# A change to a kernel

A Trainium2 kernel in raw Bass. Each change is traced through the code before it is run; then its result is given, and at the end why.

## The inputs

From the reference program:

~~~python
D_MODEL = 1024
BATCH = 1
SEQ = 256
DEPTH = 2
HEAD_DIM = 64
N_HEADS = D_MODEL // HEAD_DIM
H_FOX = N_HEADS // 2
H_NSA = N_HEADS - H_FOX
NSA_GROUPS = 2
H_MOBA = N_HEADS
D_FF = -(-(8 * D_MODEL) // (3 * 256)) * 256
ROPE_THETA = 10000.0
RMS_EPS = 1e-6
Q_BLOCK = 128
CMP_STRIDE = 16
CMP_LEN = 2 * CMP_STRIDE
CMP_HIDDEN = 4 * HEAD_DIM
SLC_BLOCK = 64
SLC_TOPN = 16
WINDOW = 512
MOBA_BLOCK = 256
MOBA_TOPK = 3
MOBA_Q_CHUNK = 32
NEG_INF = -1e30
EVEN_SPLITS = (3 * [H_FOX * HEAD_DIM] + [H_FOX] + [H_NSA * HEAD_DIM]
               + 6 * [NSA_GROUPS * HEAD_DIM] + [3 * H_NSA])
EVEN_IN = sum(EVEN_SPLITS)
EVEN_SPLIT_IDX = [int(c) for c in np.cumsum(EVEN_SPLITS)[:-1]]
DEPTH_2 = 1
HGRN_HEADS = 8
HGRN_DK = 128
HGRN_DV = D_MODEL // HGRN_HEADS
HGRN_KEY_WIDTH = HGRN_HEADS * HGRN_DK
HGRN_WIDTH = HGRN_HEADS * HGRN_DV
HGRN_CHUNK = 64
HYENA_WIDTH = D_MODEL
HYENA_SHORT = 3
HYENA_BANDS = 16
HYENA_EMB = 1 + 2 * HYENA_BANDS
HYENA_FILTER_HIDDEN = 64
def setup_inputs(seed=0):
    out = dict(first_inputs(seed))
    for name, value in second_inputs(seed + 1).items():
        if name != "x":
            out[name + "_2"] = value
    return out
def setup_inputs(seed=0):
    import zlib
    import numpy as np
    out = dict(_drawn_inputs(seed))
    spreads = {}
    factors = {'norm_mix_g_2': 8.0,
     'hgrn_lb_logits_2': 8.0,
     'hgrn_norm_g_2': 42.004,
     'hyena_conv_b_2': 28.657,
     'filt_w1_2': 3.328,
     'filt_b1_2': 8.0,
     'filt_freq1_2': 8.0,
     'filt_w2_2': 3.061,
     'filt_b2_2': 8.0,
     'filt_freq2_2': 8.0,
     'filt_w3_2': 3.058,
     'filt_decay_2': 8.0,
     'norm_ffn_g_2': 63.8,
     'norm_final_g_2': 22.893}
    for name, (base, spread) in spreads.items():
        noise = np.random.default_rng([zlib.crc32(name.encode()), seed]).standard_normal(out[name].shape)
        drawn = base * np.exp(spread * noise) if base else spread * noise
        out[name] = __import__('jax').numpy.asarray(drawn.astype(out[name].dtype))
    for name, factor in factors.items():
        out[name] = (out[name] * factor).astype(out[name].dtype)
    return out
~~~

## The kernel

This version passes the check below. Parts that the changes do not touch are left out, as marked.

~~~python
from contextlib import ExitStack
import numpy as np
import concourse.bass as bass
from concourse import mybir
ALU = mybir.AluOpType
ACT = mybir.ActivationFunctionType
F32 = mybir.dt.float32
F32R = mybir.dt.float32r
BF16 = mybir.dt.bfloat16
I32 = mybir.dt.int32
U32 = mybir.dt.uint32
AX_X = mybir.AxisListType.X
P = 128
D = 1024
KC = D // P
T = 256
TT = T // P
HD = 64
# ... lines 19 to 25 left out
NC = T // 16 - 1
# ... lines 27 to 37 left out
for _name, _n in (("fox", N_FOX), ("nsa", N_NSA), ("out0", N_OUT), ("ffn0", N_FFN), ("moba", N_MOBA),
# ... lines 39 to 52 left out
for _name, _n in (("wfg", KC * 40), ("w2k", 2 * HD), ("w2v", 2 * HD), ("pek", 16), ("pev", 16), ("bf", 1),
# ... lines 54 to 67 left out
class Own:
    def __init__(self, eng, sem, i=None, per=0, base=0):
        self.eng, self.sem, self.n, self.i, self.per, self.base = eng, sem, base, i, per, base
    def __call__(self, ins):
        self.n += 1
        ins.then_inc(self.sem, 1)
# ... lines 74 to 76 left out
def build(nc, weights, small, tables, masks, w3, decay, subkeys, gain_row, x, out):
    ctx = ExitStack()
    sems = {}
    def S(stage, what):
        name = f"{stage}_{what}"
        if name not in sems:
            sems[name] = ctx.enter_context(nc.semaphore(name))
        return sems[name]
# ... lines 85 to 102 left out
    ps = ctx.enter_context(nc.psum_tensor("ps", [P, 8, 512], F32))
# ... lines 104 to 119 left out
    hT = carve(KC, T)
# ... lines 121 to 125 left out
    def small_(name, p=P):
        a, n = SMALL[name]
        return sm[0:p, a:a + n]
# ... lines 129 to 139 left out
    YB = ps[:, 4:8, :].rearrange("p a (b t) -> p (a b) t", t=T)
    landed = [S("ring", f"landed{s}") for s in range(RING)]
    ring_used = S("ring", "used")
# ... lines 143 to 162 left out
        for tt in range(TT):
# ... lines 164 to 182 left out
        which, before = RESTS[stream]
        pe.wait_ge(S("split", which), i * per + (before + k + 1))
        return split_index(stream, k) % RING
    def split_project(pe, dst, stream, k, i=0, per=6, pre=None):
        n = slab_split(pe, stream, k, i, per)
        for c in range(KC):
            if pre is not None and c % 2 == 0:
                wait_h_split(pe, pre, c // 2 + 1)
            for t, (a, b) in enumerate(TERMS):
# ... lines 192 to 196 left out
    def split_project_rows(pe, dst, stream, k, i=0, per=6):
        n = slab_split(pe, stream, k, i, per)
        for tt in range(TT):
            for c in range(KC):
                for t, (a, b) in enumerate(TERMS):
# ... lines 202 to 210 left out
    def lead_h_scalar(act, st):
        for c in range(0, KC, 2):
            wait_h(act, st, c + 2)
            act.activation(hsplit[:, 0, c:c + 2, :], hT[:, c:c + 2, :], ACT.Copy).then_inc(S("split", "h_lead"), 1)
    def rest_h_vector(v, st, c):
        v.wait_ge(S("split", "h_lead"), HSPLITS.index(st) * 4 + c // 2 + 1)
        v.tensor_tensor(hsplit[:, 1, c:c + 2, :], hT[:, c:c + 2, :], hsplit[:, 0, c:c + 2, :],
                        ALU.subtract).then_inc(S("split", "h_rest"), 1)
    def wait_h_split(pe, st, steps=4):
# ... lines 220 to 224 left out
    def nth(st, kind=""):
# ... lines 226 to 228 left out
    def wait_h(eng, st, k=KC):
        eng.wait_ge(S("norm", "h"), KC * nth(st, "n") + k)
    def norm_scalar(act, st, src, ready, base, each, bank=7, leads=None, leads_at=3):
# ... lines 232 to 240 left out
    def norm_tensor(pe, st, bank=7):
# ... lines 242 to 246 left out
    def pre_norm_vector(v, st, g):
# ... lines 248 to 250 left out
        for c in range(KC):
            v.scalar_tensor_tensor(hT[:, c, :], xT[:, c, :], gain(g, c), rinv, ALU.mult,
# ... lines 253 to 255 left out
        if st in HSPLITS:
            rest_h_vector(v, st, KC - 2)
    def post_norm_vector(v, st, g, rests=None):
# ... lines 259 to 271 left out
    def split_columns(pe, stream, k, q, bank, i=0, per=6, pre=None):
# ... lines 273 to 275 left out
        for cc in range(2):
            c = 2 * q + cc
            for tt in range(TT):
                for t, (a, b) in enumerate(TERMS_BY_ROW):
# ... lines 280 to 285 left out
    def split_rows_output(pe, stream, k, slot, i=0, per=6, last=False):
        n = slab_split(pe, stream, k, i, per)
        for tt in range(TT):
            for t, (a, b) in enumerate(TERMS_BY_ROW):
# ... lines 290 to 375 left out
        bank = gate_bank(j)
# ... lines 377 to 412 left out
    def rows_norm_scalar(act, st, leads=None):
        steps = S("rows", "scalar")
        for tt in range(TT):
# ... lines 416 to 428 left out
        for c in range(KC):
            if c % 4 == 0:
                pe.wait_ge(S("rows", "scalar"), rows_at(st, 5, 4 + c // 4))
                pe.wait_ge(S("rows", "vector"), rows_at(st, 3, 2 + c // 4))
            for tt in range(TT):
                mm = pe.transpose(YB[:, c, tt * P:(tt + 1) * P], y_rows[:, tt, c * P:(c + 1) * P], eye)
            if c % 2:
                mm.then_inc(S("rows", "tensor"), 1)
    def rows_norm_vector(v, st, g):
        steps = S("rows", "vector")
        v.wait_ge(S("rows", "scalar"), rows_at(st, 5, 3))
        v.reciprocal(row_stats[:, 2, :], row_stats[:, 1, :]).then_inc(steps, 1)
        v.wait_ge(steps, rows_at(st, 3, 1))
        for half in range(2):
            c_ = slice(half * 512, (half + 1) * 512)
            v.tensor_scalar(y_rows[:, 1, c_], YR[:, 1, c_], row_stats[:, 2, 1:2], None, ALU.mult).then_inc(steps, 1)
        for c in range(KC):
            if c % 2 == 0:
                v.wait_ge(S("rows", "tensor"), rows_at(st, TT + KC // 2, TT + c // 2 + 1))
            ins = v.scalar_tensor_tensor(xT[:, c, :], YB[:, c, :], gain(g, c), xT[:, c, :], ALU.mult, ALU.add)
            if c % 2:
                ins.then_inc(S("norm", "x"), 1)
    SEGS = ((1, 0, T), (0, T, P))
    pos[0] = era
    attnT = carve(KC, T)
    y_rows = attnT.rearrange("p (t a) n -> p t (a n)", t=TT)
    qk_raw, qk_turn, qk_tmp = carve(2, T), carve(2, T), carve(2, T)
    vrows = carve(TT, P)
    sc_sb, pr = carve(2, 2, 384), carve(2, 2, 384)
    prT = carve(2, 2, 384)
    top, ntop, total, scale_ = carve(8), carve(8), carve(8), carve(8)
    logit, labs, lexp, lln, lf, csum = (carve(T) for _ in range(6))
    gates = carve(TT, 24)
    shared = pos[0]
    bias_q, bias_k = carve(8, T), carve(8, T)
    pos[0] = shared
    nraw, nrope = carve(4, 2 * T), carve(4, 2 * T)
    vcomp_raw = carve(2, T)
    nv = carve(4, P)
    Xk, Xv = carve(16, 2, NC), carve(16, 2, NC)
    hid, hidT = carve(2, T), carve(4, 32)
    kcT, vcmp = carve(16), carve(HD)
    cs, cp = carve(4, 16), carve(TT, 2, 32)
    ctop, csumc, cscale = carve(4), carve(4), carve(4)
    pcT = carve(T)
    att_end = pos[0]
    causal = table("causal").unsqueeze(1).to_broadcast([P, 2, 384])
    cos2 = table("cos").rearrange("p (a t) -> p a t", a=2)
    sin2 = table("sin").rearrange("p (a t) -> p a t", a=2)
    def scores_tensor(pe, q, k, bank0, bias=None):
        for hh in range(2):
            h_ = slice(HD * hh, HD * hh + HD)
            for tt, c0, keys in SEGS:
                dst = ps[:, bank0 + hh, c0:c0 + keys]
                mm = pe.matmul(dst, q[h_, tt * P:(tt + 1) * P], k[h_, 0:keys], start=True, stop=bias is None)
                if bias is not None:
                    head = bias * 2 + hh
                    mm = pe.matmul(dst, bias_q[0:16, head, tt * P:(tt + 1) * P], bias_k[0:16, head, 0:keys],
                                   start=False, stop=True)
        return mm
    def turn_probs_tensor(pe, br, bank0):
        for hh in range(2):
            for c_out, c_in in ((0, T), (P, 0), (T, P)):
                mm = pe.transpose(ps[:, bank0 + hh, c_out:c_out + P], pr[:, br, hh, c_in:c_in + P], eye)
        return mm
    def values_tensor(pe, br, v0, v1, first, last):
        for hh in range(2):
            h_ = slice(HD * hh, HD * hh + HD)
            pe.matmul(ps[h_, 7, 0:T], v0[:, h_], prT[:, br, hh, 0:T], start=first, stop=False)
            mm = pe.matmul(ps[h_, 7, P:T], v1[:, h_], prT[:, br, hh, T:T + P], start=False, stop=last)
        return mm
    BEFORE = {"fox": 0, "moba": 4}
    def pair_tensor(pe, st, s0, i, u, last, rope):
        n = i * 2 + u
        m = i * 2 + (u + BEFORE[st])
        if rope:
            pe.wait_ge(S("pair", "qk_sb"), m + 1)
            pe.matmul(ps[:, 2, :], table("rot"), qk_raw[:, :, :].rearrange("p a t -> p (a t)"), start=True,
                      stop=True).then_inc(S(st, "turned"), 1)
        project_rows(pe, ps[:, 1, 0:T].rearrange("p (a c) -> p a c", a=TT), s0 + 3 * u + 2, hT, i,
# ... lines 509 to 515 stand in the diff
        pe.wait_ge(S("pair", "probs"), m + 1)
        turn_probs_tensor(pe, 0, 5).then_inc(S("pair", "probsT"), 1)
        pe.wait_ge(S("pair", "v_sb"), m + 1)
        pe.wait_ge(S("pair", "probsT_sb"), m + 1)
        values_tensor(pe, 0, vrows[:, 0, :], vrows[:, 1, :], True, True).then_inc(S("pair", "o"), 1)
    def query_key_tensor(pe, st, s, i):
        project(pe, ps[:, 0, 0:T], s, hT, i, 6)
        project(pe, ps[:, 0, T:2 * T], s + 1, hT, i, 6).then_inc(S("pair", "qk"), 1)
    def query_key_scalar(act, st, n, rope):
        m = n + BEFORE[st]
        act.wait_ge(S("pair", "qk"), m + 1)
        if rope:
            act.activation(qk_raw[:, :, :].rearrange("p a t -> p (a t)"), ps[:, 0, :], ACT.Copy).then_inc(S("pair", "qk_sb"), 1)
        else:
            act.activation(qk_turn[:, 0, :], ps[:, 0, 0:T], ACT.Copy, scale=HD ** -0.5)
            act.activation(qk_turn[:, 1, :], ps[:, 0, T:2 * T], ACT.Copy).then_inc(S("pair", "qk_sb"), 1)
    def exps_scalar(act, br):
        for hh in range(2):
            for g, (tt, c0, keys) in enumerate(SEGS):
                m = (br * 2 + hh) * 2 + g
                ins = act.activation(pr[:, br, hh, c0:c0 + keys], sc_sb[:, br, hh, c0:c0 + keys], ACT.Exp,
                                     bias=ntop[:, m:m + 1], accum_out=total[:, m:m + 1])
        return ins
    def pair_scalar(act, st, i, u, last, rope, chunk0):
        n = i * 2 + u
        m = i * 2 + (u + BEFORE[st])
        act.wait_ge(S("pair", "v"), m + 1)
        act.activation(vrows[:, :, :].rearrange("p a c -> p (a c)"), ps[:, 1, 0:T], ACT.Copy).then_inc(S("pair", "v_sb"), 1)
        act.wait_ge(S("pair", "tops"), m + 1)
        exps_scalar(act, 0).then_inc(S("pair", "exps"), 1)
        if not last:
            query_key_scalar(act, st, n + 1, rope)
        act.wait_ge(S("pair", "o"), m + 1)
        act.activation(attnT[:, bass.ds(n + chunk0, 1), :].rearrange("p a t -> p (a t)"), ps[:, 7, 0:T],
                       ACT.Copy).then_inc(S("pair", "o_sb"), 1)
    def tops_vector(v, own, br, bank0):
        own(v.tensor_tensor(sc_sb[:, br, :, :], ps[:, bank0:bank0 + 2, 0:384], causal, ALU.add))
        m = 4 * br
        for g, (tt, c0, keys) in enumerate(SEGS):
            ins = v.tensor_reduce(top[:, m + g:m + 4:2], sc_sb[:, br, :, c0:c0 + keys], AX_X, ALU.max)
            own(ins)
        return v.tensor_scalar(ntop[:, m:m + 4], top[:, m:m + 4], -1.0, None, ALU.mult)
    def scale_probs_vector(v, br):
        for hh in range(2):
            for g, (tt, c0, keys) in enumerate(SEGS):
                m = (br * 2 + hh) * 2 + g
                p_ = pr[:, br, hh, c0:c0 + keys]
                ins = v.tensor_scalar(p_, p_, scale_[:, m:m + 1], None, ALU.mult)
        return ins
    def pair_vector(v, st, own, i, u, rope):
        n = i * 2 + u
        m = i * 2 + (u + BEFORE[st])
        if rope:
            v.wait_ge(S(st, "turned"), n + 1)
            own(v.tensor_tensor(qk_turn[:, :, :], qk_raw[:, :, :], cos2, ALU.mult))
            own(v.tensor_tensor(qk_tmp[:, :, :], ps[:, 2, :].rearrange("p (a t) -> p a t", a=2), sin2, ALU.mult))
            v.tensor_tensor(qk_turn[:, :, :], qk_turn[:, :, :], qk_tmp[:, :, :], ALU.add).then_inc(S(st, "qk_turn"), 1)
        v.wait_ge(S("pair", "scores"), m + 1)
        tops_vector(v, own, 0, 3).then_inc(S("pair", "tops"), 1)
        v.wait_ge(S("pair", "exps"), m + 1)
        own(v.reciprocal(scale_[:, 0:4], total[:, 0:4]))
        scale_probs_vector(v, 0).then_inc(S("pair", "probs"), 1)
        v.wait_ge(S("pair", "probsT"), m + 1)
        v.tensor_copy(prT[:, 0, :, :], ps[:, 5:7, 0:384]).then_inc(S("pair", "probsT_sb"), 1)
    def fox_tensor(pe, st, pre, s0):
        pe.wait_ge(S("load", "small"), 16)
# ... lines 582 to 600 stand in the diff
        act.wait_ge(S(st, "bias_steps"), 1)
        act.activation(lln[0:16, :], lexp[0:16, :], ACT.Ln).then_inc(S(st, "forget_steps"), 1)
        query_key_scalar(act, st, 0, False)
# ... lines 604 to 609 stand in the diff
        own(v.tensor_scalar(logit[0:16, :], logit[0:16, :], 0.0, None, ALU.min))
        v.wait_ge(S(st, "forget_steps"), 4)
        own(v.tensor_tensor(lf[0:16, :], logit[0:16, :], lln[0:16, :], ALU.subtract))
        own(v.memset(labs[0:16, :], 1.0))
        own(v.tensor_tensor_scan(csum[0:16, :], labs[0:16, :], lf[0:16, :], 0.0, ALU.mult, ALU.add))
        for h in range(8):
            v.tensor_scalar(bias_q[0:16, h, :], csum[0:16, :], table("cmask", 16)[:, 0:1], table("ebot", 16)[:, h:h + 1],
# ... lines 617 to 623 stand in the diff
    def moba_tensor(pe, st, pre, s0):
        wait_h(pe, pre)
        query_key_tensor(pe, st, s0, 0)
        with pe.Fori(0, 3) as i:
            for u in range(2):
                pair_tensor(pe, st, s0, i, u, False, True)
        for u in range(2):
            pair_tensor(pe, st, s0, 3, u, u == 1, True)
    def moba_scalar(act, st):
        query_key_scalar(act, st, 0, True)
        with act.Fori(0, 3) as i:
            for u in range(2):
                pair_scalar(act, st, i, u, False, True, 0)
        for u in range(2):
            pair_scalar(act, st, 3, u, u == 1, True, 0)
    def moba_vector(v, st):
        def turn(i):
            own = Own(v, S(st, "own"), i, 12)
            for u in range(2):
                pair_vector(v, st, own, i, u, True)
            own.end()
        with v.Fori(0, 3) as i:
            turn(i)
        turn(3)
    RAW = (0, "v", 1, 2, 3)
    def nsa_tensor(pe, st, s0):
        def two(bank, s, row):
            project(pe, ps[:, bank, 0:T], s, hT)
            project(pe, ps[:, bank, T:2 * T], s + 1, hT).then_inc(S(st, "raw"), 1)
        def turn(row, bank):
            pe.wait_ge(S(st, "raw_sb"), RAW.index(row) + 1)
            pe.matmul(ps[:, bank, :], table("rot"), nraw[:, row, :], start=True, stop=True).then_inc(S(st, "turned"), 1)
        pe.wait_ge(S("pair", "o_sb"), 4)
        two(0, s0, 0)
        two(1, s0 + 2, "v")
        two(2, s0 + 4, 1)
        turn(0, 6)
        project_rows(pe, ps[:, 3, 0:T].rearrange("p (a c) -> p a c", a=TT), s0 + 6, hT)
        project_rows(pe, ps[:, 3, T:2 * T].rearrange("p (a c) -> p a c", a=TT), s0 + 7, hT).then_inc(S(st, "nv"), 1)
        turn(1, 7)
        two(4, s0 + 8, 2)
        pe.wait_ge(S(st, "rope"), 2)
        two(5, s0 + 10, 3)
        turn(2, 6)
        turn(3, 7)
        for kv, X in ((0, Xk), (1, Xv)):
            pe.wait_ge(S(st, "X"), kv + 1)
            for j in range(16):
                s = s0 + 12 + 4 * kv + j // 4
                if j % 4 == 0:
                    slab_here(pe, s)
                w = slab(s)[:, (j % 4) * T:(j % 4 + 1) * T]
                mm = pe.matmul(ps[0:2 * NC, kv, 0:T], X[:, j, :, :].rearrange("p g c -> p (g c)"), w,
                               start=(j == 0), stop=(j == 15))
                if j % 4 == 0:
                    mm.then_inc(ring_used, 1)
            mm.then_inc(S(st, "hidden"), 1)
        for kv in range(2):
            pe.wait_ge(S(st, "gelu"), kv + 1)
            for kt in range(2):
                c = (kv * 2 + kt) * 32
                mm = pe.transpose(ps[:, 2, c:c + 2 * NC], hid[0:2 * NC, kv, kt * P:(kt + 1) * P], eye[0:2 * NC, 0:2 * NC])
        mm.then_inc(S(st, "hiddenT"), 1)
        pe.wait_ge(S(st, "hiddenT_sb"), 1)
        for g in range(2):
            for kt in range(2):
                pe.matmul(ps[HD * g:HD * g + HD, 3, 0:NC], small_("w2k")[:, kt * HD:(kt + 1) * HD],
                          hidT[:, kt, g * NC:(g + 1) * NC], start=(kt == 0), stop=(kt == 1))
        for g in range(2):
            for kt in range(2):
                mm = pe.matmul(ps[32 * g:32 * g + NC, 3, HD:2 * HD], hidT[:, 2 + kt, g * NC:(g + 1) * NC],
                               small_("w2v")[:, kt * HD:(kt + 1) * HD], start=(kt == 0), stop=(kt == 1))
        mm.then_inc(S(st, "comp"), 1)
        pe.wait_ge(S(st, "comp_sb"), 1)
        pe.wait_ge(S(st, "rope"), 4)
        for j in range(4):
            q = nrope[:, 2 + j // 2, (j % 2) * T:(j % 2 + 1) * T]
            for hh in range(2):
                h_ = slice(HD * hh, HD * hh + HD)
                for g, tt in enumerate((1, 0)):
                    mm = pe.matmul(ps[:, hh, 16 * g:16 * g + NC], q[h_, tt * P:(tt + 1) * P], kcT[h_, 0:NC], start=True, stop=True)
            mm.then_inc(S(st, "cscores"), 1)
            scores_tensor(pe, q, nrope[:, 1, 0:T], 3).then_inc(S(st, "scores"), 1)
            scores_tensor(pe, q, nrope[:, 1, T:2 * T], 5).then_inc(S(st, "scores"), 1)
            pe.wait_ge(S(st, "cprobs"), j + 1)
            for g, tt in enumerate((1, 0)):
                mm = pe.transpose(ps[0:HD, 0, T + tt * P:T + (tt + 1) * P], cp[:, g, :, :].rearrange("p h c -> p (h c)"), eye)
            mm.then_inc(S(st, "cprobsT"), 1)
            for br in range(2):
                pe.wait_ge(S(st, "probs"), 2 * j + br + 1)
                turn_probs_tensor(pe, br, 1 + 2 * br).then_inc(S(st, "probsT"), 1)
            for br in range(2):
                pe.wait_ge(S(st, "probsT_sb"), 2 * j + br + 1)
                if br == 0 and j > 0:
                    pe.wait_ge(S(st, "o_sb"), j)
                values_tensor(pe, br, nv[:, 2 * br, :], nv[:, 2 * br + 1, :], br == 0, False)
            pe.wait_ge(S(st, "cprobsT_sb"), j + 1)
            for hh in range(2):
                mm = pe.matmul(ps[HD * hh:HD * hh + HD, 7, 0:T], vcmp[32 * hh:32 * hh + NC, :],
                               pcT[32 * hh:32 * hh + NC, :], start=False, stop=True)
            mm.then_inc(S(st, "o"), 1)
    def nsa_scalar(act, st):
        def take(row, bank, dst):
            act.wait_ge(S(st, "raw"), RAW.index(row) + 1)
            act.activation(dst, ps[:, bank, :], ACT.Copy).then_inc(S(st, "raw_sb"), 1)
        take(0, 0, nraw[:, 0, :])
        take("v", 1, vcomp_raw[:, :, :].rearrange("p a t -> p (a t)"))
        take(1, 2, nraw[:, 1, :])
        act.wait_ge(S(st, "nv"), 1)
        act.activation(nv[:, :, :].rearrange("p a c -> p (a c)"), ps[:, 3, :], ACT.Copy)
        take(2, 4, nraw[:, 2, :])
        take(3, 5, nraw[:, 3, :])
        for kv in range(2):
            act.wait_ge(S(st, "hidden"), kv + 1)
            act.activation(hid[0:2 * NC, kv, :], ps[0:2 * NC, kv, 0:T], ACT.Gelu_apprx_tanh).then_inc(S(st, "gelu"), 1)
        act.wait_ge(S(st, "comp"), 1)
        act.activation(kcT[:, 0:NC], ps[:, 3, 0:NC], ACT.Copy)
        act.activation(vcmp[0:NC, :], ps[0:NC, 3, HD:2 * HD], ACT.Copy)
        act.activation(vcmp[32:32 + NC, :], ps[32:32 + NC, 3, HD:2 * HD], ACT.Copy).then_inc(S(st, "comp_sb"), 1)
        for j in range(4):
            act.wait_ge(S(st, "ctops"), j + 1)
            act.activation(cs[:, :, 0:NC], cs[:, :, 0:NC], ACT.Exp).then_inc(S(st, "cexps"), 1)
            for br in range(2):
                act.wait_ge(S(st, "tops"), 2 * j + br + 1)
                exps_scalar(act, br).then_inc(S(st, "exps"), 1)
            act.wait_ge(S(st, "cprobsT"), j + 1)
            act.activation(pcT[0:HD, :], ps[0:HD, 0, T:2 * T], ACT.Copy).then_inc(S(st, "cprobsT_sb"), 1)
            act.wait_ge(S(st, "o"), j + 1)
# ... lines 752 to 757 stand in the diff
            si = sin2[:, half:half + 1, :].to_broadcast([P, 2, T])
            y = nrope[:, row, :].rearrange("p (a t) -> p a t", a=2)
            own(v.tensor_tensor(y, nraw[:, row, :].rearrange("p (a t) -> p a t", a=2), co, ALU.mult))
            own(v.tensor_tensor(qk_tmp[:, :, :], ps[:, bank, :].rearrange("p (a t) -> p a t", a=2), si, ALU.mult))
            ins = v.tensor_tensor(y, y, qk_tmp[:, :, :], ALU.add)
            ins.then_inc(S(st, "rope"), 1)
            v.wait_ge(S(st, "rope"), row + 1)
        def unfold(X, src, pe_name):
            for half in range(2):
                for jh in range(2):
                    h_ = slice(HD * half, HD * half + HD)
                    for jj in range(0, 8):
                        j = 8 * jh + jj
                        a = SMALL[pe_name][0] + j
                        ins = v.tensor_scalar(X[h_, j, :, :], strided(src, 2 * j + half, [[T, 2], [16, NC]], HD * half, HD),
                                              sm[h_, a:a + 1], None, ALU.add)
            return ins
        rope(0, 6, 1)
        unfold(Xk, nrope[:, 0, :], "pek").then_inc(S(st, "X"), 1)
        v.wait_ge(S(st, "raw_sb"), RAW.index("v") + 1)
        unfold(Xv, vcomp_raw[:, :, :].rearrange("p a t -> p (a t)"), "pev").then_inc(S(st, "X"), 1)
        rope(1, 7, 1)
        rope(2, 6, 0)
        rope(3, 7, 0)
        v.wait_ge(S(st, "hiddenT"), 1)
        v.tensor_copy(hidT[:, :, 0:2 * NC], ps[:, 2, 0:P].rearrange("p (a c) -> p a c", a=4)[:, :, 0:2 * NC]).then_inc(S(st, "hiddenT_sb"), 1)
        for j in range(4):
            v.wait_ge(S(st, "cscores"), j + 1)
            add_ = table("cmpadd").rearrange("p (a c) -> p a c", a=4)[:, :, 0:NC]
            mul_ = table("cmpmul").rearrange("p (a c) -> p a c", a=4)[:, :, 0:NC]
            c4 = cs[:, :, 0:NC]
            own(v.tensor_tensor(c4.rearrange("p (g h) c -> p g h c", g=2),
                                ps[:, 0:2, 0:32].rearrange("p h (g c) -> p g h c", g=2)[:, :, :, 0:NC],
                                add_.rearrange("p (g h) c -> p g h c", g=2), ALU.add))
            own(v.tensor_reduce(ctop[:, :], c4, AX_X, ALU.max))
            v.tensor_tensor(c4, c4, ctop[:, :].unsqueeze(2).to_broadcast([P, 4, NC]), ALU.subtract).then_inc(S(st, "ctops"), 1)
            for br in range(2):
                v.wait_ge(S(st, "scores"), 2 * j + br + 1)
                tops_vector(v, own, br, 3 + 2 * br).then_inc(S(st, "tops"), 1)
            v.wait_ge(S(st, "cexps"), j + 1)
            own(v.tensor_tensor(c4, c4, mul_, ALU.mult))
            own(v.tensor_reduce(csumc[:, :], c4, AX_X, ALU.add))
            own(v.tensor_scalar(csumc[:, :], csumc[:, :], 1e-30, None, ALU.max))
            own(v.reciprocal(cscale[:, :], csumc[:, :]))
            own(v.tensor_tensor(cscale[:, :].rearrange("p (g h) -> p g h", g=2), cscale[:, :].rearrange("p (g h) -> p g h", g=2),
                                gates[:, :, 2 * j:2 * j + 2], ALU.mult))
            v.tensor_tensor(cp[:, :, :, 0:NC], cs[:, :, 0:NC].rearrange("p (g h) c -> p g h c", g=2),
                            cscale[:, :].rearrange("p (g h) -> p g h", g=2).unsqueeze(3).to_broadcast([P, 2, 2, NC]),
                            ALU.mult).then_inc(S(st, "cprobs"), 1)
            for br in range(2):
                v.wait_ge(S(st, "exps"), 2 * j + br + 1)
                m = scale_[:, 4 * br:4 * br + 4]
                own(v.reciprocal(m, total[:, 4 * br:4 * br + 4]))
                c = 8 * (br + 1) + 2 * j
                own(v.tensor_tensor(m.rearrange("p (h g) -> p g h", g=2), m.rearrange("p (h g) -> p g h", g=2),
                                    gates[:, :, c:c + 2], ALU.mult))
                scale_probs_vector(v, br).then_inc(S(st, "probs"), 1)
            for br in range(2):
                v.wait_ge(S(st, "probsT"), 2 * j + br + 1)
                v.tensor_copy(prT[:, br, :, :], ps[:, 1 + 2 * br:3 + 2 * br, 0:384]).then_inc(S(st, "probsT_sb"), 1)
    pos[0] = era
    w3_sb = carve(2 * D)
    decay_sb = carve(2 * D)
    farg, fk, fred, fhid = carve(T), carve(T), carve(T), carve(T)
    fwin, ftaps = carve(2, 2, 512), carve(2, 2, 512)
    MAGIC = 12582912.0
    TAU1 = 6.28125
    TAU2 = float(np.float32(np.round((2 * np.pi - TAU1) * 2 ** 20) / 2 ** 20))
    TAU3 = float(np.float32(2 * np.pi - TAU1 - TAU2))
    FILTER_BLOCKS = 6
    def filter_bank(j):
        return gate_bank(j)
    def filters_tensor(pe, st, j):
        if j == 0:
            pe.wait_ge(S("load", "filter"), 32)
        if j < 2:
            w, src = (small_("fw1", 33), table("zT", 33)) if j == 0 else (small_("fw2", 64), fhid[0:64, :])
            if j:
                pe.wait_ge(S(st, "hid"), 1)
            pe.matmul(ps[0:64, filter_bank(j), 0:T], w, src, start=True, stop=True).then_inc(S(st, "pre"), 1)
# ... lines 838 to 865 left out
    def filters_vector(v, own, st, j):
        if j < 2:
            v.wait_ge(S(st, "pre"), j + 1)
            fv = small_("fvec", 64)
            ins = v.tensor_scalar(farg[0:64, :], ps[0:64, filter_bank(j), 0:T], fv[:, 2 * j:2 * j + 1],
                                  fv[:, 2 * j + 1:2 * j + 2], ALU.add, ALU.mult)
            ins.then_inc(S(st, "read"), 1)
# ... lines 873 to 879 left out
        elif j < FILTER_BLOCKS:
# ... lines 881 to 888 left out
            ins = v.scalar_tensor_tensor(ftap[:, 1, :], f1, table("tapmask")[:, pt:pt + 1], w1, ALU.mult, ALU.mult)
            ins.then_inc(S(st, "read"), 1)
# ... lines 891 to 917 left out
    def split_eighth(pe, dst, stream, k, c):
# ... lines 919 to 921 left out
        for t, (a, b) in enumerate(TERMS):
# ... lines 923 to 927 left out
    def values_eighth(pe, stream, k, q, c):
# ... lines 929 to 931 left out
        if c % 2 == 0:
            cc, tt = divmod(c // 2, TT)
            for t, (a, b) in enumerate(TERMS_BY_ROW):
# ... lines 935 to 958 left out
        mm = split_eighth(pe, hgrn_input(j), st, k, c)
# ... lines 960 to 1000 left out
    def mix_scalar(act, st, h, l):
# ... lines 1002 to 1008 left out
        for x_ in range(2):
            ins = act.activation(strided(mixed, (l % 2 * 2 + x_) * T, [[2 * size, n], [size, 2], [1, size]]),
                                 strided(qakb, x_ * 2 * T, [[2 * size, n], [T + size, 2], [1, size]]), ACT.Copy)
        ins.then_inc(S(st, "mixed"), 1)
    def hgrn_in0_scalar(act, st, h):
        act.wait_ge(S(st, "in0"), h + 1)
        act.activation(sig_q[:, :], ps[:, 0, 0:T], ACT.Sigmoid)
        act.activation(sig_f[:, 1, :], ps[:, 0, T:2 * T], ACT.Sigmoid)
        act.activation(sig_n[:, 0, :], ps[:, 0, T:2 * T], ACT.Sigmoid, scale=-1.0)
    def hgrn_in1_scalar(act, st, h):
        act.wait_ge(S(st, "in1"), h + 1)
        act.activation(sig_f[:, 0, :], ps[:, 1, 0:T], ACT.Sigmoid)
        act.activation(sig_n[:, 1, :], ps[:, 1, 0:T], ACT.Sigmoid, scale=-1.0).then_inc(S(st, "gates"), 1)
    def hgrn_in2_scalar(act, st, h):
        act.wait_ge(S(st, "in2"), h + 1)
        act.activation(sig_og[:, :], ps[:, 2, 0:T], ACT.Sigmoid)
        act.activation(gate_a[:, h, :], ps[:, 2, T:2 * T], ACT.Sigmoid).then_inc(S(st, "staged"), 1)
# ... lines 1026 to 1077 left out
    def hgrn_gates_vector(v, own, st, h):
        v.wait_ge(S(st, "gates"), h + 1)
# ... lines 1080 to 1090 left out
    def keep_vector(v, st, h, k):
# ... lines 1092 to 1095 left out
        if k == 0:
            ins = v.tensor_tensor(diag, src, eye.unsqueeze(1).to_broadcast([P, 2, P]), ALU.mult)
        else:
            ins = v.copy_predicated(diag, level_masks[:, k - 1, :].unsqueeze(1).to_broadcast([P, 2, P]), src)
        ins.then_inc(S(st, "kept"), 1)
# ... lines 1101 to 1126 left out
    def hgrn_vector(v, own, st):
        pre = Own(v, S(st, "lb"))
        l2 = small_("lbl").rearrange("p (a h) -> p a h", a=2)
# ... lines 1130 to 1152 left out
    def hgrn_norm_vector(v, own, st):
# ... lines 1154 to 1156 left out
        own(v.scalar_tensor_tensor(f(oall), f(oall), small_("hg"), f(merged), ALU.mult, ALU.mult))
# ... lines 1158 to 1176 left out
        mm = split_project(pe, hyena_input(k), "hgrn", N_HGRN + s + k, i, 12)
# ... lines 1178 to 1217 left out
    def hyena_stage_scalar(act, st, n, part):
# ... lines 1219 to 1223 left out
        if part == 2:
            act.activation(gate_b[:, bass.ds(n, 1), :].rearrange("p a t -> p (a t)"), ps[:, 7, T:2 * T],
                           ACT.Sigmoid).then_inc(S(st, "gate_b"), 1)
# ... lines 1227 to 1279 left out
    def hyena_vector(v, st):
        def gates(n, parity):
# ... lines 1282 to 1286 left out
            for q in range(3):
                b_ = sm[:, bass.ds(n + (SMALL["convb"][0] + q * KC), 1)]
                ins = v.tensor_scalar(cv[:, q, :], hy[:, q, 1:T + 1], w(q, 1), b_, ALU.mult, ALU.add)
            own(ins)
            for q in range(3):
                ins = v.scalar_tensor_tensor(cv[:, q, :], hy[:, q, 0:T], w(q, 0), cv[:, q, :], ALU.mult, ALU.add)
            own(ins)
            for q in range(3):
                ins = v.scalar_tensor_tensor(cv[:, q, :], hy[:, q, 2:T + 2], w(q, 2), cv[:, q, :], ALU.mult, ALU.add)
            own(ins)
# ... lines 1297 to 1300 left out
        def tile(n, parity, last):
# ... lines 1302 to 1309 left out
            if not last:
                gates(n + 1, 1 - parity)
# ... lines 1312 to 1316 left out
        gates(0, 0)
# ... lines 1318 to 1431 left out
        for tt in range(TT):
# ... lines 1433 to 1435 left out
        for tt in range(TT):
# ... lines 1437 to 1516 left out
    def hot_vector(v, st, b):
# ... lines 1518 to 1521 left out
        for k in range(4):
            t = 4 * b + k
            ins = v.tensor_scalar(hots[:, b % 2, 0, k, :], ps_iota, picks[:, 0, t:t + 1], picks[:, 2, t:t + 1],
                                  ALU.is_equal, ALU.mult)
        ins.then_inc(S(st, "hot"), 1)
# ... lines 1527 to 1578 left out
        for tt in range(TT):
# ... lines 1580 to 1587 left out
        for tt in range(TT):
# ... lines 1589 to 1591 left out
        for tt in range(TT):
# ... lines 1593 to 1601 left out
        for tt in range(TT):
# ... lines 1603 to 1650 left out
        which, before = RESTS["peer"]
        sp.wait_ge(S("split", which), before + N_PEER - RING + 1)
        load_slab(N_SLABS, bass.AP(gain_row.tensor, gain_row.offset, [[0, P], [1, D]]))
        for tt in range(TT):
# ... lines 1655 to 1658 left out
    def _(pe):
# ... lines 1660 to 1662 left out
        fox_tensor(pe, "fox", "n0", B0["fox"])
# ... lines 1664 to 1690 left out
    def _(act):
# ... lines 1692 to 1694 left out
        fox_scalar(act, "fox")
# ... lines 1696 to 1720 left out
    def _(v):
# ... lines 1722 to 1726 left out
        v.tensor_copy(gains_sb[:, :], small_("gains")).then_inc(S("load", "made"), 1)
# ... lines 1728 to 1732 left out
        fox_vector(v, own, "fox")
# ... lines 1734 to 1761 left out
def shape_tables():
# ... lines 1763 to 1784 left out
    for g, tt in enumerate((1, 0)):
# ... lines 1786 to 1819 left out
def pack(a):
# ... lines 1821 to 1870 left out
    for h in range(HH):
        for at, n in enumerate((0, 1, 2, 4, 8)):
# ... lines 1873 to 1891 left out
    wfg = np.concatenate([o["f"], o["f"], gp], 1)
    put("wfg", wfg.reshape(KC, P, 40).transpose(1, 0, 2).reshape(P, -1))
# ... lines 1894 to 1930 left out
~~~

## The check

Each version is built for the chip and then run in the instruction-level simulator with its race detector on. The run must end, and the outputs must be finite and agree with the reference within bounds. A version can fail by a data race, a semaphore race, a deadlock, NaN or inf, wrong values, a read of memory that it has not written, or a refusal by the build. The simulator fills memory that was never written with NaN and refuses most reads of bytes that still belong to an earlier tile.

## Change 1, to the kernel above

~~~diff
--- before.py
+++ after.py
@@ -509,7 +509,9 @@
                      6).then_inc(S("pair", "v"), 1)
         pe.wait_ge(S(st, "qk_turn") if rope else S("pair", "qk_sb"), (n if rope else m) + 1)
         if not rope:
-            pe.wait_ge(S(st, "bias_steps"), 2)
+            if n == 0:
+                gate_logits_tensor(pe, st)
+            pe.wait_ge(S(st, "bias_steps"), 2 + min(n, 1))
         scores_tensor(pe, qk_turn[:, 0, :], qk_turn[:, 1, :], 3, None if rope else n).then_inc(S("pair", "scores"), 1)
         if not last:
             query_key_tensor(pe, st, s0 + 3 * (u + 1), i)
@@ -582,19 +584,20 @@
         for k in range(KC):
             wait_h(pe, pre, k + 1)
             mm = pe.matmul(ps[0:16, 6, 0:T], small_("wfg")[:, k * 40:k * 40 + 16], hT[:, k, :], start=(k == 0), stop=(k == KC - 1))
-        for g, tt in enumerate((1, 0)):
-            for k in range(KC):
-                mm = pe.matmul(ps[:, 6, T + 32 * g:T + 32 * g + 24], hT[:, k, tt * P:(tt + 1) * P],
-                               small_("wfg")[:, k * 40 + 16:k * 40 + 40], start=(k == 0), stop=(k == KC - 1))
         mm.then_inc(S(st, "logits"), 1)
         query_key_tensor(pe, st, s0, 0)
         for i in range(2):
             for u in range(2):
                 pair_tensor(pe, st, s0, i, u, i == 1 and u == 1, False)
+    def gate_logits_tensor(pe, st):
+        for g, tt in enumerate((1, 0)):
+            for k in range(KC):
+                mm = pe.matmul(ps[:, 2, 32 * g:32 * g + 24], hT[:, k, tt * P:(tt + 1) * P],
+                               small_("wfg")[:, k * 40 + 16:k * 40 + 40], start=(k == 0), stop=(k == KC - 1))
+        mm.then_inc(S(st, "logits"), 1)
     def fox_scalar(act, st):
         act.wait_ge(S(st, "logits"), 1)
         act.activation(logit[0:16, :], ps[0:16, 6, 0:T], ACT.Identity, bias=small_("bf", 16)).then_inc(S(st, "forget_steps"), 1)
-        act.activation(gates[:, :, :], ps[:, 6, T:T + 64].rearrange("p (a c) -> p a c", a=2)[:, :, 0:24], ACT.Sigmoid)
         act.activation(labs[0:16, :], ps[0:16, 6, 0:T], ACT.Abs, bias=small_("bf", 16)).then_inc(S(st, "forget_steps"), 1)
         act.wait_ge(S(st, "forget_steps"), 2)
         act.activation(lexp[0:16, :], labs[0:16, :], ACT.Exp, scale=-1.0).then_inc(S(st, "forget_steps"), 1)
@@ -604,6 +607,9 @@
         for i in range(2):
             for u in range(2):
                 pair_scalar(act, st, i, u, i == 1 and u == 1, False, 0)
+        act.wait_ge(S(st, "logits"), 2)
+        act.activation(gates[:, :, :], ps[:, 2, 0:64].rearrange("p (a c) -> p a c", a=2)[:, :, 0:24],
+                       ACT.Sigmoid).then_inc(S(st, "gates"), 1)
     def fox_vector(v, own, st):
         v.wait_ge(S(st, "forget_steps"), 3)
         v.tensor_scalar(lexp[0:16, :], lexp[0:16, :], 1.0, None, ALU.add).then_inc(S(st, "bias_steps"), 1)
@@ -617,7 +623,8 @@
                             ALU.mult, ALU.add)
             ins = v.tensor_scalar(bias_k[0:16, h, :], csum[0:16, :], table("cmask", 16)[:, 1:2],
                                   table("etop", 16)[:, h:h + 1], ALU.mult, ALU.add)
-        ins.then_inc(S(st, "bias_steps"), 1)
+            if h in (1, 7):
+                ins.then_inc(S(st, "bias_steps"), 1)
         for i in range(2):
             for u in range(2):
                 pair_vector(v, st, own, i, u, False)
@@ -752,6 +759,7 @@
             act.activation(attnT[:, 4 + j, :], ps[:, 7, 0:T], ACT.Copy).then_inc(S(st, "o_sb"), 1)
     def nsa_vector(v, own, st):
         own(v.memset(cp[:, :, :, :], 0.0))
+        v.wait_ge(S("fox", "gates"), 1)
         def rope(row, bank, half):
             v.wait_ge(S(st, "turned"), row + 1)
             co = cos2[:, half:half + 1, :].to_broadcast([P, 2, T])
~~~

### Trace

**Step 1, the diff by hunk.**
- Hunk 1, `pair_tensor`: in the non-rope path, `gate_logits_tensor` is called when `n == 0`. The `bias_steps` target becomes 2 for n=0 and 3 for n=1..3.
- Hunk 2, `fox_tensor`: the gate matmuls leave bank 6 (columns 256..343) for a new function writing bank 2 (columns 0..23 and 32..55). That function makes a second increment of `fox_logits`.
- Hunk 2 continued, `fox_scalar`: the Sigmoid reading bank 6 is removed.
- Hunk 3: the Sigmoid into `gates` now follows all four `pair_scalar` calls. It waits `logits` 2, reads bank 2 and increments the new `fox_gates`.
- Hunk 4, `fox_vector`: `bias_steps` is incremented after h=1 and after h=7.
- Hunk 5, `nsa_vector`: it waits for `fox_gates` 1 after the memset of `cp`.

**Step 2, the `bias_steps` counts.** Is the wait of n=0 enough for the heads it reads? VectorE makes increment 1 on the add into `lexp`, increment 2 at h=1 and increment 3 at h=7. `scores_tensor` reads `head = bias * 2 + hh`, so n=0 reads heads 0 and 1, n=1 reads 2 and 3, and n=3 reads 6 and 7. The wait of 2 covers `bias_q` and `bias_k` for heads 0 and 1. These are earlier instructions of VectorE's strict FIFO, or the incrementing one itself. For n=1 the target is 2 + min(1,1) = 3, which covers all heads. While PE reads heads 0 and 1, VectorE writes heads 2..7 in other bytes. ScalarE's `act.wait_ge(S(st, "bias_steps"), 1)` still precedes Ln. All three increments come from one engine in order, so the counts hold.

**Step 3, `fox_logits`.** Do two meanings share one count ambiguously? The first `then_inc` sits on the last k=7 matmul into `ps[0:16, 6, 0:T]`. The second sits on the last gate matmul of pair 0. Both are PE matmuls, which complete in program order. ScalarE waits 1 before the forget logits and 2 before the Sigmoid, so each value has one producer.

**Step 4, a possible cycle in pair 0.** PE order is: v projection, gate matmuls, wait `bias_steps` 2, scores. The gate matmuls have no new wait; `hT` was complete after `wait_h(pe, pre, k + 1)` at k=7. `bias_steps` 2 needs `forget_steps` 4 from ScalarE, which needs only `logits` 1 and `bias_steps` 1. Nothing there needs the second `logits` increment. The late Sigmoid waits for an increment PE made long before, and VectorE's new wait needs only that Sigmoid. No cycle appears.

**Step 5, matmul legality and accumulation bits.** The outputs are 128 partitions by 24 fp32 columns inside one 2 KiB bank. Group g=0 finishes k=0..7 before g=1 sets start, so clearing the bank's bits harms no open group; g=0's data stays, since the Trainium skill's PSUM page says only bits are cleared. The Sigmoid view `ps[:, 2, 0:64]` split into 2 by 32, taking 0:24, matches the written columns exactly. ScalarE may read PSUM.

**Step 6, bank 2 during fox.** Does another access share it? With rope False, `pair_tensor` skips the `ps[:, 2, :]` matmul. Projections use banks 0 and 1, scores 3 and 4, transposes 5 and 6, values 7. Bank 2 therefore keeps the gate logits through n=3.

**Step 7, bank 6 after the removal.** `turn_probs_tensor(pe, 0, 5)` writes banks 5 and 6 after `probs`. That chain runs back through tops, scores, `bias_steps` 2 and `forget_steps` 4, past ScalarE's Identity and Abs reads of bank 6. That reuse is closed.

**Step 8, who frees bank 2 for NSA.** The end of ScalarE's stream is:
- `pair_scalar` n=3: the copy from bank 7, `.then_inc(S("pair", "o_sb"), 1)`, taking `o_sb` to 4.
- `act.wait_ge(S(st, "logits"), 2)`, already met.
- Sigmoid reading `ps[:, 2, 0:64]`, increment `fox_gates`.

PE's stream in `nsa_tensor` is:
- `pe.wait_ge(S("pair", "o_sb"), 4)`
- `two(0, s0, 0)`, `two(1, s0 + 2, "v")`, `two(2, s0 + 4, 1)`
- `turn(0, 6)`, whose first line waits `raw_sb` 1.

The value `o_sb` = 4 comes from the copy before the Sigmoid. It says nothing of the Sigmoid, which may still be waiting or reading. `two(2, ...)` writes all 512 columns of bank 2, columns 0..55 included, on all 128 partitions.

**Step 9, could something else order them?** The only printed wait on `fox_gates` is VectorE's, in `nsa_vector`. PE first learns of VectorE in NSA at `rope` 2, after `two(4, ...)`. PE first learns of later ScalarE work through `raw_sb` 1, inside `turn(0, 6)`, after `two(2, ...)` has been issued. `take(0, ...)`, which makes that increment, does follow the Sigmoid on ScalarE, but its wait comes one call too late for bank 2. The body of `project` and the code between the fox and NSA calls are left out. The unchanged slab waits serve the weight ring, and nothing printed ties them to this Sigmoid. Thirty-two projection matmuls in banks 0 and 1 stand before `two(2)`, so overlap in time is unlikely, but duration is not a semaphore edge.

**Step 10, what the old code had.** The Sigmoid sat among the forget activations, before increments PE indirectly waited for. Its bank was thus released by `forget_steps`. Moving it past the last `o_sb` increment drops that edge, and hunk 5 restores only the VectorE side of `gates`.

**Step 11, the `gates` data itself.** VectorE first reads `gates` in the `cscale` product of j=0, after waiting `fox_gates` 1. The stage prefix "fox" matches, because `fox_scalar(act, "fox")` sets `st`. These bytes are written and ordered.

**Step 12, weighing.** Counts, biases, bank 6 and the VectorE side hold. One fault remains: ScalarE's read of bank 2 and PE's `two(2, ...)` write have no ordering edge. A detector that follows semaphore edges should report it. If it judged only by overlap in time, the values would be right and the version would pass. The forecast is a data race on PSUM bank 2.

Verdict before the run: it fails with a data race (chance of passing: 12 in 100).

### Result

The version failed with a data race.

~~~text
PsumBankConflict: PSUM bank conflict (core 0): PE WRITE(ps) and the earlier Activation READ(ps) both use PSUM bank 2, partitions 0-31, and nothing orders them: the earlier instruction is Activation instruction #42 and engine PE is only synchronized with Activation instructions through #41.
Prior Instruction I-8330 : ACT Activation wait:S[fox_logits]>=2 out=[dt.float32@work_set+24300:[[32768, 128], [1, 48]]] in=[dt.float32@ps_set+1024:[[4096, 128], [32, 2], [1, 24]], 0, 1, 0] func=ActivationFunctionType.Sigmoid  update:S[fox_gates]++1
Current Instruction I-703 :  PE Matmult wait:S[ring_landed1]>=96 out=[dt.float32@ps_set+1024:[[4096, 128], [1, 256]]] in=[dt.float32@work_set+5196:[[32768, 128], [1, 256]], dt.float32@ring_set+1024:[[3072, 128], [1, 128]]] start_tensor_calc=True stop_tensor_calc=False tile_size=(128, 128) tile_position=(0, 0)  update:S[ring_used]++1
~~~

## Trying a fix

Step 8 found this fault. Activation #42, I-8330, is the Sigmoid that increments fox_gates; I-703 is PE's write of columns 0 to 255 in bank 2, from `two(2, s0 + 4, 1)`. PE is synchronized only through #41, so it needs its own wait on fox_gates.

~~~diff
--- before.py
+++ after.py
@@ -664,4 +664,5 @@
         two(0, s0, 0)
         two(1, s0 + 2, "v")
+        pe.wait_ge(S("fox", "gates"), 1)
         two(2, s0 + 4, 1)
         turn(0, 6)
~~~

The wait orders the Sigmoid's read before PE's first NSA write of bank 2. Its single increment needs `o_sb` 4 and `logits` 2, both supplied by PE work already issued, so no cycle arises and no count changes. VectorE's wait for the same value stays valid. Banks 0 and 1 need no new edge. The remaining risk is a second race hidden by the first, which the printed chains do not suggest. Chance of passing: 93 in 100.

The patched version passed the check.

The run confirms that this wait closes the fault and hides no second one; the patched version was not run on a chip. It is a cure: PE waits for the read itself. It gives up only the overlap of `two(2, ...)` with a late Sigmoid. Beside the `o_sb` wait it would also hold banks 0 and 1. The forecast's "both supplied by PE work" is false of `o_sb`: ScalarE's copies increment it.

## Why change 1 failed

The Trainium skill's PSUM page gives the rule: two engines on one bank and quadrant must be ordered by semaphore, as the hardware does not arbitrate. On a chip an overlap would raise `PSUM_COLLISION` and corrupt the read; a late Sigmoid could also read projections instead of gate logits. Before the change the Sigmoid read bank 6, ahead of a `forget_steps` increment on which the reuse of that bank depended.

The trace in hindsight. The forecast was right, by the real cause. Steps 8 and 9 decided it, and both hold. One number is wrong: step 1 gives the old gate columns of bank 6 as 256..343, but `T + 32 * g:T + 32 * g + 24` is columns 256..279 and 288..311; nothing later rests on it. Step 4's list of PE's order also leaves out the `qk_sb` wait that stands before the gate matmuls; ScalarE makes that increment without `logits` 2, so there is still no cycle. Recounted: four `forget_steps` increments, three of `bias_steps`, two of `logits`, and `o_sb` 4 after four pairs all hold. Step 9 leaned on left-out lines, the body of `project` and the code between the fox and NSA calls, and its thirty-two matmuls assume eight per projection. The message settles that doubt, and also step 12's doubt whether the detector needs overlap in time: it reports missing order. The trace named no second fault, and the patched version, which adds one wait, showed none.

To carry over. When a PSUM read is moved later on its engine, check that each later access by another engine to the same bank and quadrant, a write or a read, is ordered after that read: a wait, directly or through other waits, for an increment made by that read or by a later compute instruction or drain of its engine gives that order. A new semaphore waited on only by the consumer of the result does not by itself release the bank to PE.
